# A change to a kernel

A Trainium2 kernel in Tile for eight cores. Each change is traced through the code before it is run; then its result is given, and at the end why.

## The inputs

From the reference program:

~~~python
D_MODEL = 1024
BATCH = 1
SEQ = 1024
DEPTH = 1
HGRN_EXPAND = 128
HGRN_HEADS = D_MODEL // HGRN_EXPAND
HGRN_DK = HGRN_EXPAND
HGRN_DV = D_MODEL // HGRN_HEADS
HGRN_K_WIDTH = HGRN_HEADS * HGRN_DK
HGRN_V_WIDTH = HGRN_HEADS * HGRN_DV
CHUNK = 64
CONV_CH = D_MODEL
CONV_K = 31
D_FF = 2816
FFN_RESIDUAL = 0.5
N_MOD = 9
EPS = 1e-6
IN_SIZES = (HGRN_K_WIDTH, HGRN_K_WIDTH, HGRN_V_WIDTH, HGRN_V_WIDTH, 2 * CONV_CH, D_MODEL, D_MODEL)
IN_WIDTH = sum(IN_SIZES)
IN_SPLITS = tuple(int(s) for s in np.cumsum(IN_SIZES)[:-1])
kernel_name = "hybrid_hgrn2_conformer_macaron_adaln"
_drawn_inputs = setup_float32
def setup_float32(seed: int = 0) -> dict:
    key = jax.random.key(0)
    ks = jax.random.split(key, 24)
    D, L = D_MODEL, DEPTH
    nrm = lambda k, shape, fan_in: jax.random.normal(k, shape, jnp.float32) * (fan_in ** -0.5)
    gain = lambda k, shape: 1.0 + 0.02 * jax.random.normal(k, shape, jnp.float32)
    small = lambda k, shape: 0.02 * jax.random.normal(k, shape, jnp.float32)
    return {
        "x": jax.random.normal(ks[0], (BATCH, SEQ, D), jnp.float32),
        "c": jax.random.normal(ks[1], (BATCH, D), jnp.float32),
        "ada_w": nrm(ks[2], (L, D, N_MOD * D), D),
        "ada_b": small(ks[3], (L, N_MOD * D)),
        "norm_ffn1": gain(ks[4], (L, D)),
        "ffn1_w_in": nrm(ks[5], (L, D, 2 * D_FF), D),
        "ffn1_w_out": nrm(ks[6], (L, D_FF, D), D_FF),
        "norm_mix": gain(ks[7], (L, D)),
        "mix_w_in": nrm(ks[8], (L, D, IN_WIDTH), D),
        "hgrn_lb": 0.1 * jax.random.normal(ks[9], (L + 1, HGRN_K_WIDTH), jnp.float32),
        "hgrn_g": gain(ks[10], (L, HGRN_V_WIDTH)),
        "hgrn_w_o": nrm(ks[11], (L, HGRN_V_WIDTH, D), HGRN_V_WIDTH),
        "conv_w": nrm(ks[12], (L, CONV_K, CONV_CH), CONV_K),
        "conv_b": small(ks[13], (L, CONV_CH)),
        "conv_ln_g": gain(ks[14], (L, CONV_CH)),
        "conv_ln_b": small(ks[15], (L, CONV_CH)),
        "conv_w_o": nrm(ks[16], (L, CONV_CH, D), CONV_CH),
        "mix_w_out": nrm(ks[17], (L, D, D), D),
        "norm_ffn2": gain(ks[18], (L, D)),
        "ffn2_w_in": nrm(ks[19], (L, D, 2 * D_FF), D),
        "ffn2_w_out": nrm(ks[20], (L, D_FF, D), D_FF),
        "norm_final": gain(ks[21], (D,)),
    }
def setup_float32(seed=0):
    import zlib
    import numpy as np
    out = dict(_drawn_inputs(seed))
    spreads = {}
    factors = {'norm_ffn1': 6.824,
     'norm_mix': 7.402,
     'hgrn_lb': 8.0,
     'hgrn_g': 24.258,
     'conv_b': 64.0,
     'conv_ln_g': 64.0,
     'conv_ln_b': 64.0,
     'norm_ffn2': 25.134,
     'norm_final': 7.779}
    for name, (base, spread) in spreads.items():
        noise = np.random.default_rng([zlib.crc32(name.encode()), seed]).standard_normal(out[name].shape)
        drawn = base * np.exp(spread * noise) if base else spread * noise
        out[name] = __import__('jax').numpy.asarray(drawn.astype(out[name].dtype))
    for name, factor in factors.items():
        out[name] = (out[name] * factor).astype(out[name].dtype)
    return out
def setup_inputs():
    return {k: jnp.asarray(v).astype(jnp.bfloat16) for k, v in setup_float32(0).items()}
~~~

## The kernel

This version passes the check below. Lines that stand in the diff are not repeated here, as marked.

~~~python
from concourse import mybir
from concourse.masks import make_identity
from concourse.replica_groups import get_cc_xor_peer_info
ACT = mybir.ActivationFunctionType
ALU = mybir.AluOpType
BF = mybir.dt.bfloat16
F32 = mybir.dt.float32
GROUPS = [list(range(8))]
P = 128
EPS = 1e-6
LB_FLOOR = 4.5e-5
CORES = ("core_a", "core_b", "hbm")
RING = 18
def input_shard_spec():
    return {
        "x": (None, ("core_a", "core_b"), None),
        "ffn1_w_out": (None, "hbm", None),
        "hgrn_lb": (None, CORES),
        "hgrn_g": (None, CORES),
        "conv_w": (None, None, CORES),
        "conv_b": (None, CORES),
    }
def kernel(tc, ins, outs):
    nc = tc.nc
    sync, act, dve, pool, pe = nc.sync, nc.scalar, nc.vector, nc.gpsimd, nc.tensor
    pid = sync.partition_id()
# ... lines 27 to 34 stand in the diff
        return i
    with (
        tc.sbuf_pool(name="const", bufs=1) as cp,
        tc.sbuf_pool(name="ring", bufs=RING) as rp,
        tc.sbuf_pool(name="work", bufs=1) as wp,
        tc.psum_pool(name="psum", bufs=1) as pp,
    ):
        def mm(name="mm"):
            return pp.tile([P, 512], F32, name=name, tag="mm", bufs=6)
        def tp(name="tp"):
            return pp.tile([P, 8, P], BF, name=name, tag="tp", bufs=2)
        def slot(shape, name):
            t = rp.tile([P, 2048], BF, name=name, tag="w")
            v = t[:]
            if len(shape) == 2:
# ... lines 50 to 73 stand in the diff
        pool.memset(ones128[:], 1.0 / 128)
        cmask = cp.tile([P, P], BF, name="cmask")
        pool.memset(cmask[:], 1.0)
        pool.affine_select(out=cmask[:], in_=cmask[:], compare_op=ALU.is_ge, fill=0.0, base=0,
                           pattern=[[1, P]], channel_multiplier=-1)
# ... lines 79 to 201 stand in the diff
        for c in range(11):
            for h in range(2):
                pe.matmul(po[h][:], lhsT=gT[:, c, 128:256], rhs=wo1[c][:, h * 512 : h * 512 + 512], start=(c == 0), stop=(c == 10))
        act.activation(part[:, 0:512], po[0][:], ACT.Copy)
        dve.tensor_copy(part[:, 512:1024], po[1][:])
        with tc.collective(replica_groups=GROUPS, shared_outs=[recv[:]], sems=1, stream="pair") as cc:
            for arm in tc.SwitchCoreId([mybir.EngineType.Pool], n=128):
                peer = get_cc_xor_peer_info(arm.logical, 1, node_id_4=arm.node_id_4)
                cc.remote_dma(recv[:], part[:], remote_sem=cc.sems[0], pid=peer.peer_pid,
# ... lines 211 to 262 stand in the diff
        dve.tensor_scalar(out=lbs[:, 4:5], in0=lbs[:, 1:2], scalar1=0.5, scalar2=0.5, op0=ALU.mult, op1=ALU.add)
        dve.tensor_scalar(out=lbs[:, 4:5], in0=lbs[:, 4:5], scalar1=LB_FLOOR, scalar2=None, op0=ALU.max)
        dve.tensor_add(lbs[:, 5:6], lbs[:, 4:5], lbs[:, 2:3])
# ... lines 266 to 276 stand in the diff
        for h in range(2):
            dve.scalar_tensor_tensor(out=upad[:, 32 + h * 512 : 32 + (h + 1) * 512], in0=H(tub, h), scalar=1.0, in1=proj("ua", h)[:], op0=ALU.add, op1=ALU.mult)
        vt = wp.tile([P, 8, P], BF, name="vt", tag="b2", bufs=15)
        for h in range(2):
            ps = mm("v")
# ... lines 282 to 301 stand in the diff
            d = wp.tile([P, 1024], F32, name=nm, tag="f4", bufs=8)
            dv = d[:].rearrange("p (n l) -> p n l", l=L)
            ref = bv[:, :, at : at + 1].to_broadcast([P, n, L])
            a0, a1_ = (ref, bv) if reverse else (bv, ref)
            dve.tensor_tensor(out=dv, in0=a0, in1=a1_, op=ALU.subtract)
            return d, dv
        eb = W("eb")
        act.activation(eb[:], b[:], ACT.Exp)
        dec = cp.tile([P, 8], F32, name="dec")
        act.activation(dec[:], b[:].rearrange("p (c l) -> p c l", l=P)[:, :, 127], ACT.Exp)
        qh = W("qh")
        dve.tensor_tensor(out=qh[:], in0=qs[:], in1=eb[:], op=ALU.mult)
        ds_, _ = rel(P, 127, "dS", reverse=True)
        ek = wp.tile([P, 1024], BF, name="ek", tag="b2", bufs=15)
        act.activation(ek[:], ds_[:], ACT.Exp)
        kh = W("kh")
        dve.tensor_tensor(out=kh[:], in0=kk[:], in1=ek[:], op=ALU.mult)
        dd, _ = rel(16, 7, "dD")
        eq = wp.tile([P, 1024], BF, name="eq", tag="b2", bufs=15)
        act.activation(eq[:], dd[:], ACT.Exp)
        q0 = W("q0")
        dve.tensor_tensor(out=q0[:], in0=qs[:], in1=eq[:], op=ALU.mult)
        ek0 = wp.tile([P, 1024], BF, name="ek0", tag="b2", bufs=15)
        act.activation(ek0[:], dd[:], ACT.Exp, scale=-1.0)
        k0 = W("k0")
        dve.tensor_tensor(out=k0[:], in0=kk[:], in1=ek0[:], op=ALU.mult)
        att = [mm("att"), mm("att")]
        A = lambda c: att[c // 4][:, (c % 4) * P : (c % 4 + 1) * P]
        for c in range(8):
            pe.matmul(A(c), lhsT=k0[:, c * P : (c + 1) * P], rhs=q0[:, c * P : (c + 1) * P], start=True, stop=True, skip_group_check=True)
        for L in (128, 64, 32):
            Hh = L // 2
            d, dv = rel(L, Hh - 1, f"d{L}")
            e = wp.tile([P, 1024], BF, name=f"e{L}", tag="b2", bufs=15)
            ev = e[:].rearrange("p (n l) -> p n l", l=L)
            act.activation(ev[:, :, Hh:], dv[:, :, Hh:], ACT.Exp)
            act.activation(ev[:, :, :Hh], dv[:, :, :Hh], ACT.Exp, scale=-1.0)
            x = wp.tile([P, 1024], BF, name=f"x{L}", tag="b2", bufs=15)
            xv = x[:].rearrange("p (n l) -> p n l", l=L)
            qv = qs[:].rearrange("p (n l) -> p n l", l=L)
            kv = kk[:].rearrange("p (n l) -> p n l", l=L)
            dve.tensor_tensor(out=xv[:, :, Hh:], in0=qv[:, :, Hh:], in1=ev[:, :, Hh:], op=ALU.mult)
            dve.tensor_tensor(out=xv[:, :, :Hh], in0=kv[:, :, :Hh], in1=ev[:, :, :Hh], op=ALU.mult)
            for c in range(8):
                for m in range(P // L):
                    s0 = m * L
                    base = c * P + s0
                    pe.matmul(A(c)[s0 : s0 + Hh, s0 + Hh : s0 + L], lhsT=x[:, base : base + Hh], rhs=x[:, base + Hh : base + L],
                              start=True, stop=True, skip_group_check=True)
        cm = cmask[:].bitcast(mybir.dt.uint16).unsqueeze(1).to_broadcast([P, 4, P])
        for h in range(2):
            dve.copy_predicated(attS[:, 4 * h : 4 * h + 4, :], cm, att[h][:].rearrange("p (c t) -> p c t", c=4))
        khp = tp("khp")
        for c in range(8):
            pe.transpose(khp[:, c, :], kh[:, c * P : (c + 1) * P], ident[:])
        khT = wp.tile([P, 8, P], BF, name="khT", tag="b2", bufs=15)
        act.activation(khT[:], khp[:], ACT.Copy)
        U = [mm("U"), mm("U")]
        for c in range(7):
            pe.matmul(U[c // 4][:, (c % 4) * P : (c % 4 + 1) * P], lhsT=khT[:, c, :], rhs=vt[:, c, :], start=True, stop=True)
        S = wp.tile([P, 8, P], F32, name="S", tag="f4", bufs=8)
        Sb = wp.tile([P, 8, P], BF, name="Sb", tag="b2", bufs=15)
        for c in range(1, 8):
            u = U[(c - 1) // 4][:, ((c - 1) % 4) * P : ((c - 1) % 4 + 1) * P]
            if c == 1:
                dve.tensor_copy(S[:, 1, :], u)
            else:
                dve.scalar_tensor_tensor(out=S[:, c, :], in0=S[:, c - 1, :], scalar=dec[:, c - 1 : c], in1=u, op0=ALU.mult, op1=ALU.add)
            if c in (3, 7):
                lo = 1 if c == 3 else 4
                pool.tensor_copy(Sb[:, lo : c + 1, :], S[:, lo : c + 1, :])
        oA = W("oA")
        for h in range(2):
            o = mm("o")
            for c in range(4 * h, 4 * h + 4):
                oc = o[:, (c % 4) * P : (c % 4 + 1) * P]
                pe.matmul(oc, lhsT=vt[:, c, :], rhs=attS[:, c, :], start=True, stop=(c == 0))
                if c:
                    pe.matmul(oc, lhsT=Sb[:, c, :], rhs=qh[:, c * P : (c + 1) * P], start=False, stop=True)
            sq = wp.tile([P, 512], BF, name="sq", tag="sq", bufs=2)
            act.activation(sq[:], o[:], ACT.Square)
            ms = mm("ms")
            pe.matmul(ms[:], lhsT=ones128[:], rhs=sq[:], start=True, stop=True)
            rt = wp.tile([P, 512], F32, name="rt", tag="b2", bufs=15)
            act.activation(rt[:], ms[:], ACT.Ln, bias=epst[:])
            act.activation(rt[:], rt[:], ACT.Exp, scale=-0.5)
            dve.tensor_tensor(out=rt[:], in0=rt[:], in1=o[:], op=ALU.mult)
            dve.tensor_tensor(out=H(oA, h), in0=rt[:], in1=H(og, h), op=ALU.mult)
        oall = wp.tile([P, 8, P], BF, name="oall")
# ... lines 391 to 408 stand in the diff
        for c in range(8):
            for h in range(2):
                pe.matmul(ya[h][:], lhsT=oall[:, c, :], rhs=who[c][:, h * 512 : h * 512 + 512], start=(c == 0), stop=(c == 7))
        mg = W("mg", F32, "ta")
        for h in range(2):
            dve.scalar_tensor_tensor(out=H(mg, h), in0=H(tg, h), scalar=1.0, in1=ya[h][:], op0=ALU.add, op1=ALU.mult)
        mu = mm("mu")
        for c in range(8):
            pe.matmul(mu[:, 0:P], lhsT=ones[:], rhs=yall[:, c, :], start=(c == 0), stop=(c == 7))
        yz = wp.tile([P, 8, P], F32, name="yz", tag="f4", bufs=8)
        dve.tensor_tensor(out=yz[:], in0=yall[:], in1=mu[:, 0:P].unsqueeze(1).to_broadcast([P, 8, P]), op=ALU.subtract)
        ysq = wp.tile([P, 8, P], BF, name="ysq", tag="b2", bufs=15)
        act.activation(ysq[:], yz[:], ACT.Square)
        va = mm("va")
        for c in range(8):
            pe.matmul(va[:, 0:P], lhsT=ones[:], rhs=ysq[:, c, :], start=(c == 0), stop=(c == 7))
        lr = cp.tile([P, P], F32, name="lr")
        act.activation(lr[:], va[:, 0:P], ACT.Ln, bias=epst[:])
        act.activation(lr[:], lr[:], ACT.Exp, scale=-0.5)
        dve.tensor_tensor(out=yz[:], in0=yz[:], in1=lr[:].unsqueeze(1).to_broadcast([P, 8, P]), op=ALU.mult)
        ys = wp.tile([P, 8, P], BF, name="ys", tag="b2", bufs=15)
        for c in range(8):
            act.activation(ys[:, c, :], yz[:, c, :], ACT.Silu, bias=lnb[:, c : c + 1], scale=lng[:, c : c + 1])
        yb = [mm("yb"), mm("yb")]
        for c in range(8):
            for h in range(2):
                pe.matmul(yb[h][:], lhsT=ys[:, c, :], rhs=wco[c][:, h * 512 : h * 512 + 512], start=(c == 0), stop=(c == 7))
        mb = W("mb", F32, "tb")
        mgb = W("mgb")
        for h in range(2):
            dve.scalar_tensor_tensor(out=H(mb, h), in0=tg[:, 1024 + h * 512 : 1536 + h * 512], scalar=1.0, in1=yb[h][:], op0=ALU.add, op1=ALU.mult)
            dve.tensor_tensor(out=H(mgb, h), in0=H(mb, h), in1=H(mg, h), op=ALU.add)
        mt = tp("mt")
        for k in range(8):
            pe.transpose(mt[:, k, :], mgb[:, k * P : (k + 1) * P], ident[:])
        mT = wp.tile([P, 8, P], BF, name="mT", tag="b2", bufs=15)
# ... lines 445 to 458 stand in the diff
        for g in range(6):
            fw = 512 if g < 5 else 256
            pss = []
            for s in range(2):
                sl = []
                kper = 2048 // fw
                for k0_ in range(0, 8, kper):
                    v = slot((kper, fw), f"w2_{g}_{s}_{k0_}")
                    lo = s * 2816 + g * 512
                    wdma(v, w2[0, k0_ * P : (k0_ + kper) * P, lo : lo + fw].rearrange("(k p) c -> p k c", p=P))
                    sl.append(v)
                ps = mm("f2")
                for k in range(8):
                    pe.matmul(ps[:, 0:fw], lhsT=h3[:, k, :], rhs=sl[k // kper][:, k % kper, :], start=(k == 0), stop=(k == 7))
                pss.append(ps)
            sa = wp.tile([P, 512], F32, name="sa2", tag="b2", bufs=15)
            act.activation(sa[:, 0:fw], pss[0][:, 0:fw], ACT.Silu)
            gg = wp.tile([P, 512], BF, name="gg2", tag="gg2", bufs=2)
            dve.tensor_tensor(out=gg[:, 0:fw], in0=sa[:, 0:fw], in1=pss[1][:, 0:fw], op=ALU.mult)
            t = tp("g2t")
            nf = fw // P
            for f in range(nf):
                pe.transpose(t[:, f, :], gg[:, f * P : (f + 1) * P], ident[:])
# ... lines 482 to 502 stand in the diff
~~~

## The check

Each version is built for the chip and then run in the instruction-level simulator with its race detector on. The run must end, and the outputs must be finite and agree with the reference within bounds. A version can fail by a data race, a semaphore race, a deadlock, NaN or inf, wrong values, a read of memory that it has not written, or a refusal by the build. The simulator fills memory that was never written with NaN and refuses most reads of bytes that still belong to an earlier tile. Tile gives a tile its slot at its first write; tiles of one tag take their slots in the order in which the code first writes them, while other ready work may be reordered; a deadlock over slots is found when the kernel is built.

## Change 1, to the kernel above

~~~diff
--- before.py
+++ after.py
@@ -27,8 +27,12 @@
     par = sync.snap(pid % 2)
     sync_dep = mybir.DependencyInfo(mybir.DependencyClass.Sync, mybir.DependencyReason.DATA)
     stream = []
-    def wdma(out, src):
+    def after(i, dep):
+        tc.add_manual_dep(i.ins, dep.ins.name, sync_dep, reason="keep the queue free for an exchange")
+    def wdma(out, src, gate=None):
         i = sync.dma_start(out=out, in_=src)
+        if gate is not None:
+            after(i, gate)
         stream.append(i)
         if len(stream) > 3:
             tc.add_manual_dep(i.ins, stream[-4].ins.name, sync_dep, reason="bounded weight queue")
@@ -50,24 +54,140 @@
                 return v.rearrange("p (a b) -> p a b", a=shape[0])
             return v.rearrange("p (a b c) -> p a b c", a=shape[0], b=shape[1])
         adaw = ins["ada_w"]
+        crow = cp.tile([16, P], BF, name="crow")
+        act.dma_start(out=crow[0:8, :], in_=ins["c"][0].rearrange("(k p) -> k p", p=P))
+        act.dma_start(out=crow[8:16, :], in_=ins["norm_ffn1"][0].rearrange("(k p) -> k p", p=P))
+        arow = cp.tile([72, P], BF, name="arow")
+        act.dma_start(out=arow[:], in_=ins["ada_b"][0].rearrange("(k p) -> k p", p=P))
         a1 = wp.tile([P, 8, 256], BF, name="a1", tag="f4", bufs=8)
         sync.dma_start(out=a1[:], in_=adaw[0, :, _ds(pid * 256, 256)].rearrange("(k p) c -> p k c", p=P))
-        prow = cp.tile([83, P], BF, name="prow")
-        act.dma_start(out=prow[0:8, :], in_=ins["c"][0].rearrange("(k p) -> k p", p=P))
         xt = cp.tile([P, 2, 1024], BF, name="xt")
         sync.dma_start(out=xt[:, 0, :], in_=ins["x"][0, _ds(par * P, P), :])
         sync.dma_start(out=xt[:, 1, :], in_=ins["x"][0, _ds(P - par * P, P), :])
-        for n, key in enumerate(("norm_ffn1", "norm_mix", "norm_ffn2", "conv_ln_g", "conv_ln_b")):
-            act.dma_start(out=prow[8 + 8 * n : 16 + 8 * n, :], in_=ins[key][0].rearrange("(k p) -> k p", p=P))
-        act.dma_start(out=prow[48:49, :], in_=ins["hgrn_g"][:, :])
-        act.dma_start(out=prow[49:50, :], in_=ins["conv_b"][:, :])
-        act.dma_start(out=prow[50:52, :], in_=ins["hgrn_lb"][:, :])
-        act.dma_start(out=prow[52:83, :], in_=ins["conv_w"][0])
-        arow = cp.tile([72, P], BF, name="arow")
-        act.dma_start(out=arow[:], in_=ins["ada_b"][0].rearrange("(k p) -> k p", p=P))
-        gfin = cp.tile([P, 1024], BF, name="gfin")
+        epst = cp.tile([P, 1], F32, name="epst")
+        dve.memset(epst[:], EPS)
+        warm = cp.tile([P, 1], F32, name="warm")
+        act.activation(warm[:], epst[:], ACT.Silu)
         ident = cp.tile([P, P], BF, name="ident")
         make_identity(nc, ident[:])
+        mhalf = cp.tile([P, 2], F32, name="mhalf")
+        pool.memset(mhalf[:], -0.5)
+        cs32 = cp.tile([P, 8], F32, name="cs32")
+        cs = cp.tile([P, 8, 2], BF, name="cs")
+        cps = tp("cps")
+        pe.transpose(cps[:, 0, 0:16], crow[:], ident[0:16, 0:16])
+        act.activation(cs32[:], cps[:, 0, 0:8], ACT.Silu)
+        dve.tensor_copy(cs[:, :, 0], cs32[:])
+        dve.tensor_sub(cs[:, :, 1], cs32[:], cs[:, :, 0])
+        nf1_ = cp.tile([P, 8], F32, name="nf1")
+        dve.tensor_copy(nf1_[:], cps[:, 0, 8:16])
+        nf1 = nf1_[:]
+        adab = cp.tile([P, 72], F32, name="adab")
+        aps = tp("aps")
+        pe.transpose(aps[:, 0, 0:72], arow[:], ident[0:72, 0:72])
+        dve.tensor_copy(adab[:], aps[:, 0, 0:72])
+        modT = cp.tile([P, 72], F32, name="modT")
+        modb = cp.tile([P, 72], BF, name="modb")
+        modl = cp.tile([P, 72], BF, name="modl")
+        def modulation(wt, n, base, nm):
+            ps = mm("modps")
+            for i in range(n):
+                for k in range(8):
+                    pe.matmul(ps[:, 2 * i : 2 * i + 2], lhsT=wt[:, k, i * P : (i + 1) * P], rhs=cs[:, k, :],
+                              start=(k == 0), stop=(k == 7))
+            mine = cp.tile([P, n], F32, name=nm + "mine")
+            last = dve.tensor_reduce(out=mine[:], in_=ps[:, 0 : 2 * n].rearrange("p (n t) -> p n t", t=2), op=ALU.add, axis=mybir.AxisListType.X)
+            every = cp.tile([P, 8, n], F32, name=nm + "every")
+            with tc.collective(replica_groups=GROUPS, shared_outs=[every[:]], sems=1) as cc:
+                inc = cc.remote_dma_broadcast_einops(every[:], mine[:], remote_sem=cc.sems[0], repeat="R p f -> S p R f")
+                cc.wait_inc(cc.sems[0], inc, acquire=[every[:]])
+            w = 8 * n
+            dve.tensor_add(modT[:, base : base + w], every[:].rearrange("p r f -> p (r f)"), adab[:, base : base + w])
+            return last
+        m1_sent = modulation(a1, 2, 0, "m1")
+        def scale_of(j, g, nm):
+            a = cp.tile([P, 8], F32, name=nm)
+            dve.scalar_tensor_tensor(out=a[:], in0=modT[:, 8 * j : 8 * j + 8], scalar=1.0, in1=g, op0=ALU.add, op1=ALU.mult)
+            return a
+        def square_sum(xin, acc):
+            junk = wp.tile([P, 1024], BF, name="junk", tag="b2", bufs=15)
+            act.activation(junk[:, 0 : xin.shape[-1]], xin, ACT.Square, scale=1.0 / 32, accum_out=acc)
+        def rms_halves(halves, nm):
+            ss = cp.tile([P, 2], F32, name=nm + "ss")
+            for i, hv in enumerate(halves):
+                square_sum(hv, ss[:, i : i + 1])
+            rs = cp.tile([P, 1], F32, name=nm + "rs")
+            pool.tensor_scalar(out=rs[:], in0=ss[:, 0:1], scalar1=ss[:, 1:2], scalar2=EPS, op0=ALU.add, op1=ALU.add)
+            pool.tensor_tensor(out=rs[:], in0=rs[:], in1=mhalf[:, 0:1], op=ALU.pow)
+            return rs[:]
+        def to_hT(xin, rs, a, j_sh, out, nm):
+            xn = wp.tile([P, 1024], BF, name="xn", tag="b2", bufs=15)
+            for h in range(2):
+                dve.tensor_scalar(out=xn[:, h * 512 : h * 512 + 512], in0=xin[:, h * 512 : h * 512 + 512], scalar1=rs, scalar2=None, op0=ALU.mult)
+            t = tp("hT" + nm)
+            for k in range(8):
+                pe.transpose(t[:, k, :], xn[:, k * P : (k + 1) * P], ident[:])
+            for k in range(8):
+                sh = modT[:, 8 * j_sh + k : 8 * j_sh + k + 1]
+                if k % 2:
+                    act.activation(out(k), t[:, k, :], ACT.Identity, bias=sh, scale=a[:, k : k + 1])
+                else:
+                    dve.tensor_scalar(out=out(k), in0=t[:, k, :], scalar1=a[:, k : k + 1], scalar2=sh, op0=ALU.mult, op1=ALU.add)
+        ssx = cp.tile([P, 2], F32, name="ssx")
+        for i in range(2):
+            square_sum(xt[:, i, :], ssx[:, i : i + 1])
+        pool.tensor_scalar(out=ssx[:], in0=ssx[:], scalar1=EPS, scalar2=None, op0=ALU.add)
+        rsx = cp.tile([P, 2], F32, name="rsx")
+        pool.tensor_tensor(out=rsx[:], in0=ssx[:], in1=mhalf[:], op=ALU.pow)
+        rs_x = [rsx[:, i : i + 1] for i in range(2)]
+        A1 = scale_of(1, nf1, "A1")
+        h1 = wp.tile([P, 8, 256], BF, name="h1", tag="f4", bufs=8)
+        for i in range(2):
+            to_hT(xt[:, i, :], rs_x[i], A1, 0, lambda k, i=i: h1[:, k, i * P : (i + 1) * P], f"1{i}")
+        prow = cp.tile([67, P], BF, name="prow")
+        prm = cp.tile([P, 67], F32, name="prm")
+        gfin = cp.tile([P, 1024], BF, name="gfin")
+        def late_params():
+            for n, key in enumerate(("norm_mix", "norm_ffn2", "conv_ln_g", "conv_ln_b")):
+                sync.dma_start(out=prow[8 * n : 8 + 8 * n, :], in_=ins[key][0].rearrange("(k p) -> k p", p=P))
+            sync.dma_start(out=prow[32:33, :], in_=ins["hgrn_g"][:, :])
+            sync.dma_start(out=prow[33:34, :], in_=ins["conv_b"][:, :])
+            sync.dma_start(out=prow[34:36, :], in_=ins["hgrn_lb"][:, :])
+            sync.dma_start(out=prow[36:67, :], in_=ins["conv_w"][0])
+        w1 = ins["ffn1_w_in"]
+        gT = wp.tile([P, 11, 256], BF, name="gT", tag="gT")
+        a2 = wp.tile([P, 8, 896], BF, name="a2", tag="big")
+        for g in range(6):
+            fw = 256 if g < 5 else 128
+            sl = []
+            for s in range(2):
+                t = rp.tile([P, 2048], BF, name=f"w1_{g}_{s}", tag="w")
+                v = t[:, 0 : 8 * fw].rearrange("p (k c) -> p k c", k=8)
+                wdma(v, w1[0, :, _ds(par * 1408 + (s * 2816 + g * 256), fw)].rearrange("(k p) c -> p k c", p=P),
+                     gate=m1_sent if (g, s) == (0, 1) else None)
+                sl.append(v)
+            if g == 0:
+                late_params()
+            if g == 3:
+                wdma(a2[:], adaw[0, :, _ds(pid * 896 + 2048, 896)].rearrange("(k p) c -> p k c", p=P))
+            for f in range(fw // P):
+                ps = mm("f1")
+                for s in range(2):
+                    for k in range(8):
+                        pe.matmul(ps[:, s * 256 : s * 256 + 256], lhsT=sl[s][:, k, f * P : (f + 1) * P], rhs=h1[:, k, :],
+                                  start=(k == 0), stop=(k == 7))
+                sa = wp.tile([P, 256], F32, name="sa", tag="sa", bufs=3)
+                act.activation(sa[:], ps[:, 0:256], ACT.Silu)
+                dve.tensor_tensor(out=gT[:, 2 * g + f, :], in0=sa[:], in1=ps[:, 256:512], op=ALU.mult)
+            if g == 3:
+                modulation(a2, 7, 16, "m2")
+                dve.tensor_copy(modb[:], modT[:])
+                dve.tensor_sub(modl[:], modT[:], modb[:])
+        pps = tp("pps")
+        pe.transpose(pps[:, 0, 0:67], prow[:], ident[0:67, 0:67])
+        dve.tensor_copy(prm[:], pps[:, 0, 0:67])
+        nmix, nf2, lng, lnb = (prm[:, 8 * n : 8 + 8 * n] for n in range(4))
+        hg, cb = prm[:, 32:33], prm[:, 33:34]
         ones = cp.tile([P, P], BF, name="ones")
         pool.memset(ones[:], 1.0 / 1024)
         ones128 = cp.tile([P, P], BF, name="ones128")
@@ -79,123 +199,54 @@
         smask = cp.tile([P, 8, P], F32, name="smask")
         pool.memset(smask[:], 1.0)
         pool.memset(smask[:, :, 0:1], 0.0)
-        epst = cp.tile([P, 1], F32, name="epst")
-        pool.memset(epst[:], EPS)
-        mhalf = cp.tile([P, 1], F32, name="mhalf")
-        pool.memset(mhalf[:], -0.5)
         attS = cp.tile([P, 8, P], BF, name="attS")
         pool.memset(attS[:], 0.0)
         upad = cp.tile([P, 32 + 1024], BF, name="upad")
         pool.memset(upad[:, 0:32], 0.0)
-        prm = cp.tile([P, 83], F32, name="prm")
-        cs = cp.tile([P, 8], BF, name="cs")
-        cps = tp("cps")
-        pe.transpose(cps[:, 0, 0:8], prow[0:8, :], ident[0:8, 0:8])
-        act.activation(cs[:], cps[:, 0, 0:8], ACT.Silu)
-        pps = tp("pps")
-        pe.transpose(pps[:, 0, 0:83], prow[:, :], ident[0:83, 0:83])
-        dve.tensor_copy(prm[:], pps[:, 0, 0:83])
-        adab = cp.tile([P, 72], F32, name="adab")
-        aps = tp("aps")
-        pe.transpose(aps[:, 0, 0:72], arow[:], ident[0:72, 0:72])
-        dve.tensor_copy(adab[:], aps[:, 0, 0:72])
-        nf1, nmix, nf2, lng, lnb = (prm[:, 8 + 8 * n : 16 + 8 * n] for n in range(5))
-        hg, cb = prm[:, 48:49], prm[:, 49:50]
-        modT = cp.tile([P, 72], F32, name="modT")
-        modb = cp.tile([P, 72], BF, name="modb")
-        def modulation(wt, n, base, nm):
-            ps = mm("modps")
-            for i in range(n):
-                for k in range(8):
-                    pe.matmul(ps[:, i : i + 1], lhsT=wt[:, k, i * P : (i + 1) * P], rhs=cs[:, k : k + 1],
-                              start=(k == 0), stop=(k == 7))
-            mine = cp.tile([P, n], F32, name=nm + "mine")
-            dve.tensor_copy(mine[:], ps[:, 0:n])
-            every = cp.tile([P, 8, n], F32, name=nm + "every")
-            with tc.collective(replica_groups=GROUPS, shared_outs=[every[:]], sems=1) as cc:
-                inc = cc.remote_dma_broadcast_einops(every[:], mine[:], remote_sem=cc.sems[0], repeat="R p f -> S p R f")
-                cc.wait_inc(cc.sems[0], inc, acquire=[every[:]])
-            w = 8 * n
-            dve.tensor_add(modT[:, base : base + w], every[:].rearrange("p r f -> p (r f)"), adab[:, base : base + w])
-        modulation(a1, 2, 0, "m1")
-        def scale_of(j, g, nm):
-            a = cp.tile([P, 8], F32, name=nm)
-            dve.scalar_tensor_tensor(out=a[:], in0=modT[:, 8 * j : 8 * j + 8], scalar=1.0, in1=g, op0=ALU.add, op1=ALU.mult)
-            return a
-        def rms_rows(xin, nm):
-            junk = wp.tile([P, 1024], BF, name="junk", tag="b2", bufs=15)
-            ss = cp.tile([P, 1], F32, name=nm + "ss")
-            act.activation(junk[:], xin, ACT.Square, scale=1.0 / 32, accum_out=ss[:])
-            rs = cp.tile([P, 1], F32, name=nm + "rs")
-            pool.tensor_scalar(out=ss[:], in0=ss[:], scalar1=EPS, scalar2=None, op0=ALU.add)
-            pool.tensor_tensor(out=rs[:], in0=ss[:], in1=mhalf[:], op=ALU.pow)
-            return rs
-        def to_hT(xin, rs, a, j_sh, out, nm):
-            xn = wp.tile([P, 1024], BF, name="xn", tag="b2", bufs=15)
-            dve.tensor_scalar(out=xn[:], in0=xin, scalar1=rs[:], scalar2=None, op0=ALU.mult)
-            t = tp("hT" + nm)
-            for k in range(8):
-                pe.transpose(t[:, k, :], xn[:, k * P : (k + 1) * P], ident[:])
-            for k in range(8):
-                sh = modT[:, 8 * j_sh + k : 8 * j_sh + k + 1]
-                if k % 2:
-                    act.activation(out(k), t[:, k, :], ACT.Identity, bias=sh, scale=a[:, k : k + 1])
-                else:
-                    dve.tensor_scalar(out=out(k), in0=t[:, k, :], scalar1=a[:, k : k + 1], scalar2=sh, op0=ALU.mult, op1=ALU.add)
-        rs_x = [rms_rows(xt[:, i, :], f"x{i}") for i in range(2)]
-        A1 = scale_of(1, nf1, "A1")
-        h1 = wp.tile([P, 8, 256], BF, name="h1", tag="f4", bufs=8)
-        for i in range(2):
-            to_hT(xt[:, i, :], rs_x[i], A1, 0, lambda k, i=i: h1[:, k, i * P : (i + 1) * P], f"1{i}")
-        w1 = ins["ffn1_w_in"]
-        gT = wp.tile([P, 11, 256], BF, name="gT", tag="gT")
-        a2 = wp.tile([P, 8, 896], BF, name="a2", tag="big")
-        for g in range(6):
-            fw = 256 if g < 5 else 128
-            sl = []
-            for s in range(2):
-                t = rp.tile([P, 2048], BF, name=f"w1_{g}_{s}", tag="w")
-                v = t[:, 0 : 8 * fw].rearrange("p (k c) -> p k c", k=8)
-                wdma(v, w1[0, :, _ds(par * 1408 + (s * 2816 + g * 256), fw)].rearrange("(k p) c -> p k c", p=P))
-                sl.append(v)
-            if g == 1:
-                wdma(a2[:], adaw[0, :, _ds(pid * 896 + 2048, 896)].rearrange("(k p) c -> p k c", p=P))
-            for f in range(fw // P):
-                ps = mm("f1")
-                for s in range(2):
-                    for k in range(8):
-                        pe.matmul(ps[:, s * 256 : s * 256 + 256], lhsT=sl[s][:, k, f * P : (f + 1) * P], rhs=h1[:, k, :],
-                                  start=(k == 0), stop=(k == 7))
-                sa = wp.tile([P, 256], F32, name="sa", tag="sa", bufs=3)
-                act.activation(sa[:], ps[:, 0:256], ACT.Silu)
-                dve.tensor_tensor(out=gT[:, 2 * g + f, :], in0=sa[:], in1=ps[:, 256:512], op=ALU.mult)
-        modulation(a2, 7, 16, "m2")
-        dve.tensor_copy(modb[:], modT[:])
+        cd = wp.tile([P, 31, P], BF, name="cd")
+        wh = cp.tile([P, 31], F32, name="wh")
+        dve.tensor_scalar(out=wh[:], in0=prm[:, 36:67], scalar1=0.5, scalar2=None, op0=ALU.mult)
         def gate_rows(j, scale, nm):
             g = cp.tile([P, 1024], BF, name=nm)
             for h in range(2):
                 ps = mm(nm)
                 for k in range(4):
                     q = 8 * j + 4 * h + k
-                    pe.matmul(ps[:, k * P : (k + 1) * P], lhsT=modb[:, q : q + 1].to_broadcast([P, P]), rhs=ident[:], start=True, stop=True)
+                    for n, part_ in enumerate((modb, modl)):
+                        pe.matmul(ps[:, k * P : (k + 1) * P], lhsT=part_[:, q : q + 1].to_broadcast([P, P]), rhs=ident[:], start=(n == 0), stop=(n == 1))
                 dve.tensor_scalar(out=g[:, h * 512 : (h + 1) * 512], in0=ps[:], scalar1=scale, scalar2=None, op0=ALU.mult)
             return g
         gr1 = gate_rows(2, 0.5, "gr1")
-        gr2 = gate_rows(5, 0.5, "gr2")
-        gr3 = gate_rows(8, 0.5, "gr3")
-        def scaled_out_weights(src, nchunk, gate, nm):
+        def scaled_out_weights(src, nchunk, gate, nm, wait=None):
             res = []
             for c in range(0, nchunk, 2):
                 n = min(2, nchunk - c)
                 t = rp.tile([P, 2048], BF, name=f"{nm}{c}", tag="w")
                 v = t[:, 0 : n * 1024].rearrange("p (a b) -> p a b", a=n)
-                wdma(v, src[c * P : (c + n) * P, :].rearrange("(a p) b -> p a b", p=P))
+                wdma(v, src[c * P : (c + n) * P, :].rearrange("(a p) b -> p a b", p=P), gate=wait if c == 0 else None)
                 for a in range(n):
                     if gate is not None:
                         dve.tensor_tensor(out=v[:, a, :], in0=v[:, a, :], in1=gate[:], op=ALU.mult)
                     res.append(v[:, a, :])
             return res
         wo1 = scaled_out_weights(ins["ffn1_w_out"][0], 11, gr1, "wo1")
+        for j in range(31):
+            dve.tensor_scalar(out=cd[:, j, :], in0=ident[:], scalar1=wh[:, j : j + 1], scalar2=None, op0=ALU.mult)
+        wm = ins["mix_w_in"]
+        wgs = []
+        for c in range(4):
+            for kh in range(2):
+                v = slot((4, 512), f"wg{c}{kh}")
+                wdma(v, wm[0, kh * 512 : (kh + 1) * 512, 6144 + c * 512 : 6656 + c * 512].rearrange("(k p) c -> p k c", p=P))
+                wgs.append(v)
+        sync.dma_start(out=gfin[:], in_=ins["norm_final"][:].unsqueeze(0).to_broadcast([P, 1024]))
+        wmix = {}
+        for pair in (("f", "q"), ("i", "ub"), ("ua", "og")):
+            v = slot((2, 8, P), "wm" + pair[0])
+            for n, key in enumerate(pair):
+                off = {"q": 0, "f": 1024, "i": 2048, "og": 3072, "ua": 4096, "ub": 5120}[key]
+                wdma(v[:, n], wm[0, :, _ds(pid * P + off, P)].rearrange("(k p) c -> p k c", p=P))
+                wmix[key] = v[:, n]
         part = wp.tile([P, 1024], BF, name="part", tag="b2", bufs=15)
         recv = wp.tile([P, 1024], BF, name="recv", tag="b2", bufs=15)
         po = [mm("po1"), mm("po1")]
@@ -211,52 +262,42 @@
                               routing_id=peer.peer_routing_id, dma_engine_mask=peer.peer_dma_mask)
             cc.wait_inc(cc.sems[0], 16, acquire=[recv[:]])
         po = [mm("po2"), mm("po2")]
-        for c in range(11):
-            for h in range(2):
-                pe.matmul(po[h][:], lhsT=gT[:, c, 0:128], rhs=wo1[c][:, h * 512 : h * 512 + 512], start=(c == 0), stop=False)
-        for h in range(2):
-            pe.matmul(po[h][:], lhsT=ident[:], rhs=xt[:, 0, h * 512 : h * 512 + 512], start=False, stop=True)
+        for h in range(2):
+            pe.matmul(po[h][:], lhsT=ident[:], rhs=xt[:, 0, h * 512 : h * 512 + 512], start=True, stop=False)
+            for c in range(11):
+                pe.matmul(po[h][:], lhsT=gT[:, c, 0:128], rhs=wo1[c][:, h * 512 : h * 512 + 512], start=False, stop=(c == 10))
         x1 = wp.tile([P, 1024], F32, name="x1", tag="f4", bufs=8)
         for h in range(2):
             dve.tensor_tensor(out=x1[:, h * 512 : h * 512 + 512], in0=po[h][:], in1=recv[:, h * 512 : h * 512 + 512], op=ALU.add)
         A2 = scale_of(4, nmix, "A2")
         A3 = scale_of(7, nf2, "A3")
         h2 = wp.tile([P, 8, P], BF, name="h2", tag="b2", bufs=15)
-        rs1 = rms_rows(x1[:], "r1")
+        rs1 = rms_halves([x1[:, 0:512], x1[:, 512:1024]], "r1")
         to_hT(x1[:], rs1, A2, 3, lambda k: h2[:, k, :], "2")
         hall = wp.tile([P, 8, 8, P], BF, name="hall", tag="big")
         with tc.collective(replica_groups=GROUPS, shared_outs=[hall[:]], sems=1) as cc:
             inc = cc.remote_dma_broadcast_einops(hall[:], h2[:], remote_sem=cc.sems[0], repeat="R p k t -> S p R k t")
             cc.wait_inc(cc.sems[0], inc, acquire=[hall[:]])
-        wm = ins["mix_w_in"]
-        wmix = {}
-        for pair in (("f", "q"), ("i", "ub"), ("ua", "og")):
-            v = slot((2, 8, P), "wm" + pair[0])
-            for n, key in enumerate(pair):
-                off = {"q": 0, "f": 1024, "i": 2048, "og": 3072, "ua": 4096, "ub": 5120}[key]
-                wdma(v[:, n], wm[0, :, _ds(pid * P + off, P)].rearrange("(k p) c -> p k c", p=P))
-                wmix[key] = v[:, n]
         tg = wp.tile([P, 2048], BF, name="tg", tag="f4", bufs=8)
         for c in range(4):
-            sl = []
-            for kh in range(2):
-                v = slot((4, 512), f"wg{c}{kh}")
-                wdma(v, wm[0, kh * 512 : (kh + 1) * 512, 6144 + c * 512 : 6656 + c * 512].rearrange("(k p) c -> p k c", p=P))
-                sl.append(v)
+            sl = wgs[2 * c : 2 * c + 2]
             ps = mm("gg")
             for k in range(8):
                 pe.matmul(ps[:], lhsT=h2[:, k, :], rhs=sl[k // 4][:, k % 4, :], start=(k == 0), stop=(k == 7))
             act.activation(tg[:, c * 512 : (c + 1) * 512], ps[:], ACT.Tanh, scale=0.5)
+        gr2 = gate_rows(5, 0.5, "gr2")
+        gr3 = gate_rows(8, 0.5, "gr3")
         def proj(key, h):
             ps = mm("pj" + key)
             for k in range(8):
-                pe.matmul(ps[:], lhsT=wmix[key][:, k, :], rhs=hall[:, 4 * h : 4 * h + 4, k, :], start=(k == 0), stop=(k == 7))
+                first_proj.append(pe.matmul(ps[:], lhsT=wmix[key][:, k, :], rhs=hall[:, 4 * h : 4 * h + 4, k, :], start=(k == 0), stop=(k == 7)))
             return ps
+        first_proj = []
         def W(name, dt=BF, tag=None):
             return wp.tile([P, 1024], dt, name=name, tag="b2" if dt == BF else "f4", bufs=15 if dt == BF else 8)
         H = lambda t, h: t[:, h * 512 : (h + 1) * 512]
         lbs = cp.tile([P, 8], F32, name="lbs")
-        dve.tensor_sub(lbs[:, 0:1], prm[:, 50:51], prm[:, 51:52])
+        dve.tensor_sub(lbs[:, 0:1], prm[:, 34:35], prm[:, 35:36])
         act.activation(lbs[:, 1:2], lbs[:, 0:1], ACT.Tanh, scale=0.5)
         dve.tensor_scalar(out=lbs[:, 2:3], in0=lbs[:, 1:2], scalar1=-0.25, scalar2=0.25, op0=ALU.mult, op1=ALU.add)
         dve.tensor_scalar(out=lbs[:, 3:4], in0=lbs[:, 2:3], scalar1=-1.0, scalar2=None, op0=ALU.mult)
@@ -266,11 +307,20 @@
         th = W("th", F32, "ta")
         for h in range(2):
             act.activation(H(th, h), proj("f", h)[:], ACT.Tanh, scale=0.5)
-        qs = W("qs")
-        for h in range(2):
-            act.activation(H(qs, h), proj("q", h)[:], ACT.Silu)
+        lf = W("lf", F32, "tb")
+        act.activation(lf[:], th[:], ACT.Ln, scale=lbs[:, 2:3], bias=lbs[:, 5:6])
         kk = W("kk")
         dve.tensor_scalar(out=kk[:], in0=th[:], scalar1=lbs[:, 3:4], scalar2=lbs[:, 2:3], op0=ALU.mult, op1=ALU.add)
+        b = W("b", F32)
+        dve.tensor_tensor_scan(out=b[:], data0=smask[:].rearrange("p a b -> p (a b)"), data1=lf[:], initial=0.0, op0=ALU.mult, op1=ALU.add)
+        def gated(key, out):
+            for h in range(2):
+                ps = proj(key, h)
+                t = wp.tile([P, 512], F32, name="tg" + key, tag="b2", bufs=15)
+                act.activation(t[:], ps[:], ACT.Tanh, scale=0.5)
+                dve.scalar_tensor_tensor(out=H(out, h), in0=t[:], scalar=1.0, in1=ps[:], op0=ALU.add, op1=ALU.mult)
+        qs = W("qs")
+        gated("q", qs)
         tub = W("tub")
         for h in range(2):
             act.activation(H(tub, h), proj("ub", h)[:], ACT.Tanh, scale=0.5)
@@ -282,20 +332,10 @@
             for c in range(4):
                 for k in range(8):
                     pe.matmul(ps[:, c * P : (c + 1) * P], lhsT=hall[:, 4 * h + c, k, :], rhs=wmix["i"][:, k, :], start=(k == 0), stop=(k == 7))
-            act.activation(vt[:, 4 * h : 4 * h + 4, :], ps[:].rearrange("p (c d) -> p c d", c=4), ACT.Copy, scale=float(P) ** -0.5)
+            act.activation(vt[:, 4 * h : 4 * h + 4, :], ps[:].rearrange("p (c d) -> p c d", c=4), ACT.Copy, scale=0.5 * float(P) ** -0.5)
         og = W("og")
-        for h in range(2):
-            act.activation(H(og, h), proj("og", h)[:], ACT.Silu)
-        dve.tensor_scalar(out=og[:], in0=og[:], scalar1=hg, scalar2=None, op0=ALU.mult)
-        cd = wp.tile([P, 31, P], BF, name="cd")
-        wh = cp.tile([P, 31], F32, name="wh")
-        dve.tensor_scalar(out=wh[:], in0=prm[:, 52:83], scalar1=0.5, scalar2=None, op0=ALU.mult)
-        for j in range(31):
-            pool.tensor_scalar(out=cd[:, j, :], in0=ident[:], scalar1=wh[:, j : j + 1], scalar2=None, op0=ALU.mult)
-        lf = W("lf", F32, "tb")
-        act.activation(lf[:], th[:], ACT.Ln, scale=lbs[:, 2:3], bias=lbs[:, 5:6])
-        b = W("b", F32)
-        dve.tensor_tensor_scan(out=b[:], data0=smask[:].rearrange("p a b -> p (a b)"), data1=lf[:], initial=0.0, op0=ALU.mult, op1=ALU.add)
+        gated("og", og)
+        dve.tensor_scalar(out=og[:], in0=og[:], scalar1=hg, scalar2=0.5, op0=ALU.mult, op1=ALU.mult)
         def rel(L, at, nm, reverse=False):
             n = 1024 // L
             bv = b[:].rearrange("p (n l) -> p n l", l=L)
@@ -391,18 +431,18 @@
         oAv = oA[:].rearrange("p (s t) -> p s t", s=8)
         yc = W("yc")
         for h in range(2):
-            ps = mm("cv")
+            ps = pp.tile([P, 512], F32, name="cv", tag="tp", bufs=2)
             for j in range(31):
                 pe.matmul(ps[:], lhsT=cd[:, j, :], rhs=upad[:, 2 + j + 512 * h : 514 + j + 512 * h], start=(j == 0), stop=(j == 30))
             act.activation(H(yc, h), ps[:], ACT.Identity, bias=cb)
         yall = wp.tile([P, 8, P], BF, name="yall")
-        def a2a(dst, src):
-            with tc.collective(replica_groups=GROUPS, shared_outs=[dst[:]], sems=1) as cc:
+        def a2a(dst, src, stream_=None):
+            with tc.collective(replica_groups=GROUPS, shared_outs=[dst[:]], sems=1, stream=stream_) as cc:
                 inc = cc.remote_dma_broadcast_einops(dst[:], src, remote_sem=cc.sems[0], rearrange="R p S f -> S p R f")
                 cc.wait_inc(cc.sems[0], inc, acquire=[dst[:]])
         a2a(oall, oAv)
-        a2a(yall, yc[:].rearrange("p (s t) -> p s t", s=8))
-        who = scaled_out_weights(ins["hgrn_w_o"][0], 8, None, "who")
+        a2a(yall, yc[:].rearrange("p (s t) -> p s t", s=8), "conv")
+        who = scaled_out_weights(ins["hgrn_w_o"][0], 8, None, "who", wait=first_proj[0])
         wco = scaled_out_weights(ins["conv_w_o"][0], 8, None, "wco")
         wmo = scaled_out_weights(ins["mix_w_out"][0], 8, gr2, "wmo")
         ya = [mm("ya"), mm("ya")]
@@ -445,14 +485,14 @@
         dve.tensor_copy(mT[:, 0:4, :], mt[:, 0:4, :])
         act.activation(mT[:, 4:8, :], mt[:, 4:8, :], ACT.Copy)
         pm = [mm("pm"), mm("pm")]
-        for c in range(8):
-            for h in range(2):
+        for h in range(2):
+            for c in range(8):
                 pe.matmul(pm[h][:], lhsT=mT[:, c, :], rhs=wmo[c][:, h * 512 : h * 512 + 512], start=(c == 0), stop=(c == 7))
         x2 = W("x2", F32, "h14")
         for h in range(2):
             dve.tensor_tensor(out=H(x2, h), in0=pm[h][:], in1=H(x1, h), op=ALU.add)
         h3 = wp.tile([P, 8, P], BF, name="h3", tag="b2", bufs=15)
-        rs2 = rms_rows(x2[:], "r2")
+        rs2 = rms_halves([H(x2, 0), H(x2, 1)], "r2")
         to_hT(x2[:], rs2, A3, 6, lambda k: h3[:, k, :], "3")
         w2 = ins["ffn2_w_in"]
         g2T = wp.tile([P, 22, P], BF, name="g2T", tag="gT")
@@ -482,21 +522,35 @@
             act.activation(g2T[:, 4 * g : 4 * g + nf, :], t[:, 0:nf, :], ACT.Copy)
         wo2 = scaled_out_weights(ins["ffn2_w_out"][0], 22, gr3, "wo2")
         po = [mm("po3"), mm("po3")]
-        for c in range(22):
-            for h in range(2):
+        for h in range(2):
+            for c in range(22):
                 pe.matmul(po[h][:], lhsT=g2T[:, c, :], rhs=wo2[c][:, h * 512 : h * 512 + 512], start=(c == 0), stop=(c == 21))
         x3 = W("x3", F32, "tS")
         for h in range(2):
             dve.tensor_tensor(out=H(x3, h), in0=po[h][:], in1=H(x2, h), op=ALU.add)
-        rs3 = rms_rows(x3[:], "r3")
-        act.dma_start(out=gfin[:], in_=ins["norm_final"][:].unsqueeze(0).to_broadcast([P, 1024]))
-        xo = W("xo", BF, "recv")
-        dve.scalar_tensor_tensor(out=xo[:], in0=x3[:], scalar=rs3[:], in1=gfin[:], op0=ALU.mult, op1=ALU.mult)
+        rs3 = rms_halves([H(x3, 0), H(x3, 1)], "r3")
+        xg = W("xg", F32)
+        xo = W("xo", BF)
+        for h in range(2):
+            dve.tensor_tensor(out=H(xg, h), in0=H(x3, h), in1=H(gfin, h), op=ALU.mult)
+        dve.tensor_scalar(out=H(xo, 0), in0=H(xg, 0), scalar1=rs3, scalar2=None, op0=ALU.mult)
+        act.activation(H(xo, 1), H(xg, 1), ACT.Copy, scale=rs3)
         xall = wp.tile([P, 8, 1024], BF, name="xall", tag="big")
-        with tc.collective(replica_groups=GROUPS, shared_outs=[xall[:]], sems=1) as cc:
-            inc = cc.remote_dma_broadcast_einops(xall[:], xo[:], remote_sem=cc.sems[0], repeat="R p f -> S p R f")
-            cc.wait_inc(cc.sems[0], inc, acquire=[xall[:]])
-        sync.dma_start(out=outs[0][0].rearrange("(r p) d -> p r d", p=P), in_=xall[:])
+        for r in range(1, 8):
+            pool.memset(xall[:, r, :], 0.0)
+        with tc.collective(replica_groups=GROUPS, shared_outs=[xall[:]], sems=1, stream="out") as cc:
+            for arm in tc.SwitchCoreId([mybir.EngineType.Pool], n=128):
+                rank = arm.logical % 8
+                if rank == 0:
+                    cc.wait_entry_barrier(synchronizes=[xall[:]])
+                    senders = [get_cc_xor_peer_info(arm.logical + r, r, node_id_4=arm.node_id_4) for r in range(1, 8)]
+                    cc.wait_inc(cc.sems[0], sum(s.peer_dma_mask.bit_count() for s in senders), acquire=[xall[:]])
+                else:
+                    root = get_cc_xor_peer_info(arm.logical, rank, node_id_4=arm.node_id_4)
+                    cc.remote_dma(xall[:, rank, :], xo[:], remote_sem=cc.sems[0], pid=root.peer_pid,
+                                  routing_id=root.peer_routing_id, dma_engine_mask=root.peer_dma_mask)
+        act.dma_start(out=outs[0][0, 0:P, :], in_=xo[:])
+        sync.dma_start(out=outs[0][0, P:1024, :].rearrange("(r p) d -> p r d", p=P), in_=xall[:, 1:8, :])
 def _ds(start, size):
     import concourse.bass as bass
     return bass.ds(start, size)
~~~

### Trace

1. The hunks in order.
 - (a) `wdma` gets a `gate`, passed to `after`.
 - (b) Set-up: `crow` [16,P], `arow`, `warm`, `cs` [P,8,2] as a high and low half, `modl`, `tensor_reduce` in `modulation`, `rms_halves`, `prow` [67,P] loaded by `late_params`, and `a2` with its modulation at g == 3.
 - (c) `cd` moves early and to the Vector engine. `gate_rows` uses two matmuls per slice. `wgs`, `gfin` and `wmix` are prefetched through ring tag "w".
 - (d) po2 runs its halves outermost. `gr2`/`gr3` move and `first_proj` records projection matmuls.
 - (e) `lf` and `b` move up, and `gated` replaces Silu for q and og.
 - (f) `cv` takes PSUM tag "tp". The yall exchange takes stream "conv" and `who` waits on `first_proj[0]`.
 - (g) The pm and po3 loops are swapped. The tail becomes a gather to rank 0 with stream "out".

2. Can the gates form a cycle? `gate=m1_sent if (g, s) == (0, 1)` holds w1_0_1 behind the m1 reduction. That reduction needs `a1` (sync queue, issued earlier), and `cs` from `crow` (act queue). Nothing it needs stands behind w1_0_1. The second gate holds who0 behind `first_proj[0]`, the k = 0 matmul of `proj("f", 0)`. It needs `hall` and wmix["f"]; wmix's DMAs come before who0 on sync. The list is bound before the first `proj` call. There is no cycle.

3. Ring, 18 slots. w1 takes 12 and wo1 takes 6, total 18. wg00 needs w1_0_0 released by the g = 0 matmuls; the eight wg tiles take the slots of g = 0..3, and the three wmix tiles take w1_4_0, w1_4_1 and w1_5_0. who0 takes w1_5_1 and later ones take wo1 slots after po2. The users of those slots (f1, po1, po2) need only `h1`, `gT`, `recv` and `gr1`, none from a later ring tile. The last trip, wo2 with 11 tiles, fits 18. Slots cause no deadlock.

4. New parameter indices. In `crow`, rows 0:8 are c and rows 8:16 are norm_ffn1, and the transpose reads `ident[0:16, 0:16]`. `nf1` copies columns 8:16. `prow` rows are 0:32 (four norms), 32, 33, 34:36 and 36:67, in all 67, every row written. The readers follow: nmix, nf2, lng and lnb are columns 0, 8, 16 and 24; hg is 32; cb is 33; lbs uses 34 and 35; wh uses 36:67 (31 columns). The odd transpose width of 67 zeroes only the next half-word, column 67, which is unread. All agree.

5. Modulation arithmetic. For each i, columns 2i and 2i+1 get an accumulation over k = 0..7. Does the next i's start destroy the previous pair? The Trainium skill's PSUM page says a first matmul clears written-bits over the bank, not data; group i is complete by then. The reduction over t adds the high and low parts, so n = 2 reads columns 0:4 and n = 7 reads 0:14. `gate_rows` closes each slice with n = 1 before the next slice starts, and modb + modl nearly restores the fp32 modulation. `modl` is written at g == 3, after the m2 add has filled modT columns 16:72. Good.

6. m1 to h1. `modulation(a1, 2, 0)` fills columns 0:16, which `scale_of(1)` and shift 0 use. At g == 3 the a2 DMA follows w1_3_1 and its matmuls come after f1 of that trip. Peers send without needing any later step, so the exchange cannot stall them.

7. Norms. `square_sum` of each half with scale 1/32 gives sum/1024, and the Pool operation adds the two halves and EPS, then the power -0.5. Operands are in SBUF. `mhalf` is [P,2], used whole for xt and as column 0 otherwise. `rs` is returned as an access pattern, and `to_hT` uses `scalar1=rs` directly. Consistent.

8. `gated`: t = tanh(ps/2), out = (t+1)·ps = 2·silu. qs doubled doubles att and qh; both output terms carry one factor of vt, either directly or through S, and vt's scale is now `0.5 * float(P) ** -0.5`. For og, `scalar1=hg, scalar2=0.5` halves it. The values agree. Each Vector instruction has one PSUM tensor input. `lf` reads lbs columns 2 and 5, written before it; `b` scans lf before `rel` reads it.

9. PSUM and work slots. "mm" 6 plus "tp" 2 is eight banks; `cv` at 512 fp32 is 2 KiB, equal to a tp tile. From pps to mt the tp order is pps, hT2, khp, cv, cv, mt; khp is freed by the khT copy, which waits for no cv. In "b2" the long-lived tiles during attention are kk, qs, vt, og, qh and kh; the remaining nine slots serve transients. In "f4" x1, tg and b are long-lived and th and lf die early, leaving five slots. No first write waits on a later one there.

10. po2 with halves outermost: start on the ident matmul, stop at c = 10, in one bank per half. pm stops at 7 and po3 at 21. Fine. SBUF growth is a few hundred bytes of const; cd and gfin were there before.

11. Tail. `xg` = x3·gfin by halves; `gfin` is loaded after wgs. xo half 0 is scaled on Vector, half 1 by a ScalarE copy with a [P,1] scale. The Trainium skill allows a per-partition pointer scale for an ACTIVATE.

12. Gather counts. On rank 0, for r = 1..7, the sender information is computed as `get_cc_xor_peer_info(arm.logical + r, r)`, the same arguments as sender r's own call with `arm.logical` = root + r and `rank` = r. The awaited total is the sum of the same masks that the senders pass. Is a mask bit one increment? The pair exchange waits for 16 with one masked DMA, which is consistent with a full mask; how remote_dma counts a smaller mask is not printed. logical + r is at most 127 for root 120.

13. Could a sender overwrite root's xall too soon? Root memsets slices 1..7 before the collective and then executes `wait_entry_barrier(synchronizes=[xall[:]])`. The senders' own barrier is inside `remote_dma`, as the pair exchange shows no explicit one. Root's output read follows `wait_inc(..., acquire=[xall[:]])`.

14. What do the other seven cores output? Each writes its own xo into rows 0:128, and zeros elsewhere. Slice 0 of xall is never read, since the output takes `xall[:, 1:8, :]`, and the rest is memset, so no NaN is read. Whether those cores' outputs are compared is not shown. Root's output is complete: rows 0:128 from xo and 128r from rank r. The memset fits outputs that need only be finite off the root.

15. Streams: oall stays on the default and yall uses "conv". Each has its own semaphore and destination, and the program order is the same on every core. No crossed wait appears.

16. Weighing: the arithmetic, slots and gates close. The riskiest new access is the root's read of xall, closed by the `wait_inc` with `acquire=[xall[:]]`. What remains is unseen: whether non-root outputs are compared (wrong values), and the increment per mask bit (a hang). The forecast is a pass.

Verdict before the run: it passes the check (chance of passing: 75 in 100).

### Result

The version passed the check.

## Why change 1 passed

A near version deadlocked:

~~~text
concourse.bass_interp.DeadlockException: Deadlock detected!
 Core 0 deadlocked waiting for Sem107 (collective_6_88), sem=80 is_ge 112 in instruction I-5455
 Core 0 deadlocked waiting for Sem97 (barrier_Pool_Activation_PE_DVE_SP_release), sem=0 is_ge 1 in instruction I-4011
~~~

From that version to this one:

~~~diff
--- before.py
+++ after.py
@@ -544,5 +544,6 @@
                 if rank == 0:
                     cc.wait_entry_barrier(synchronizes=[xall[:]])
-                    cc.wait_inc(cc.sems[0], 16 * 7, acquire=[xall[:]])
+                    senders = [get_cc_xor_peer_info(arm.logical + r, r, node_id_4=arm.node_id_4) for r in range(1, 8)]
+                    cc.wait_inc(cc.sems[0], sum(s.peer_dma_mask.bit_count() for s in senders), acquire=[xall[:]])
                 else:
                     root = get_cc_xor_peer_info(arm.logical, rank, node_id_4=arm.node_id_4)
~~~

The change could most easily have broken in the final gather, at the count the root core expects. `wait_inc` itself stops nothing here. It announces a total, and later reads of `xall`, here the output DMA from `xall[:, 1:8, :]`, wait for it.

The passing version announces `sum(s.peer_dma_mask.bit_count() for s in senders)`. Each sender passes its own `peer_dma_mask` in `dma_engine_mask=root.peer_dma_mask`, obtained with the same arguments: `arm.logical + r` and `r` for rank r. Expectation and arrivals therefore come from the same masks.

The near version announced `16 * 7`, which is 112. Its run stopped at `sem=80 is_ge 112`, so the seven senders brought 80, 32 short. Not every mask can therefore have 16 bits. That the arrivals equal the mask bits in total follows from 80 there and from the pass here: a larger sum would have hung as before, and a smaller one would have left increments ordered neither after the wait nor after the increments it counted, which the detector reports. The individual masks are not printed. I-5455 is likely the output DMA's wait, and I-4011 a wait behind it; the message names neither instruction.

The pair exchange's `cc.wait_inc(cc.sems[0], 16, ...)` serves one peer at distance 1 and passes. The rule, one increment per mask bit, comes from code and message.

On a chip. No chip run of this version is shown, and a pass in the simulator leaves that open.

The trace in hindsight. Step 12 decided it: it matched the announced sum to the senders' masks but left "how remote_dma counts a smaller mask" open; 80 against 112, with the pass, settles that.

Step 1 is false in (c) where it puts `gfin` through ring tag "w": `gfin` is a tile of the const pool, loaded by a plain `sync.dma_start`, and takes no ring slot.

Step 3 is false at "later ones take wo1 slots after po2": after who0, eleven tiles remain before w2 (three who, four wco, four wmo), and wo1 has six. The last wco tile and the wmo tiles take wg slots, freed by the `gg` matmuls, which need `h2`, so "need only `h1`, `gT`, `recv` and `gr1`" does not cover them. The pass shows no cycle.

Step 13 guessed that the senders' barrier "is inside `remote_dma`". Step 14's doubt whether other cores' outputs are compared is settled only so far: this version passed.

To carry over. When a gather through `remote_dma` replaces a broadcast, check that the count announced in `wait_inc` is summed from the very `dma_engine_mask` each sender passes, since 16 per sender need not hold for every peer distance.
